# A change to a kernel

A Trainium2 kernel in raw Bass. Each change is traced through the code before it is run; then its result is given, and at the end why.

## The inputs

From the reference program:

~~~python
D_MODEL = 1024
BATCH = 1
SEQ = 256
DEPTH = 1
N_MIXERS = 4
EPS = 1e-6
CONV_WIDTH = 31
HGRN_EXPAND = 128
HGRN_HEADS = D_MODEL // HGRN_EXPAND
HGRN_CHUNK = 64
POOL_WINDOWS = (2, 4, 8, 16)
POOL_GROUPS = len(POOL_WINDOWS)
POOL_DIM = D_MODEL // POOL_GROUPS
SB_HEADS = 16
SB_HEAD_DIM = D_MODEL // SB_HEADS
SB_BLOCK = 128
MOE_GROUPS = 4
MOE_EXPERTS_PER_GROUP = 8
MOE_EXPERTS = MOE_GROUPS * MOE_EXPERTS_PER_GROUP
MOE_TOP_K = 2
MOE_HIDDEN = D_MODEL // 2
MOE_BLOCK = 128
DEPTH_2 = 2
N_A = DEPTH_2 // 2
N_B = DEPTH_2 - N_A
H_A = 16
NOPE_A = 64
ROPE_A = 32
V_A = 64
Q_LORA = 768
KV_LORA = 256
WIDTH_A = H_A * V_A
QBLOCK = 128
H_B = 16
HD_B = 64
WIDTH_B = H_B * HD_B
MOBA_BLOCK = 256
MOBA_TOPK = 3
QCHUNK = 8
THETA = 10000.0
LN_EPS = 1e-5
RMS_EPS = 1e-6
ALPHA = (2 * DEPTH_2) ** 0.25
BETA = (8 * DEPTH_2) ** (-0.25)
_drawn_inputs = setup_inputs
def setup_inputs(seed=0):
    out = dict(first_inputs(seed))
    for name, value in second_inputs(seed + 1).items():
        if name != "x":
            out[name + "_2"] = value
    return out
def setup_inputs(seed=0):
    import zlib
    import numpy as np
    out = dict(_drawn_inputs(seed))
    spreads = {}
    factors = {'ada_b': 3.007,
     'norm_mix_g': 5.403,
     'conv_b_in': 8.0,
     'conv_b_dw': 7.356,
     'conv_ln_g': 4.909,
     'conv_ln_b': 6.692,
     'moe_b_rg': 8.0,
     'moe_b_re': 8.0,
     'mla_q_norm_2': 8.0,
     'mla_kv_norm_2': 8.0}
    for name, (base, spread) in spreads.items():
        noise = np.random.default_rng([zlib.crc32(name.encode()), seed]).standard_normal(out[name].shape)
        drawn = base * np.exp(spread * noise) if base else spread * noise
        out[name] = __import__('jax').numpy.asarray(drawn.astype(out[name].dtype))
    for name, factor in factors.items():
        out[name] = (out[name] * factor).astype(out[name].dtype)
    return out
~~~

## The kernel

This version passes the check below. Parts that the changes do not touch are left out, as marked.

~~~python
from contextlib import ExitStack
import numpy as np
import concourse.bass as bass
from concourse import mybir
ALU = mybir.AluOpType
ACT = mybir.ActivationFunctionType
F32 = mybir.dt.float32
I32 = mybir.dt.int32
AX = mybir.AxisListType
P = 128
T = 256
NT = T // P
D = 1024
KD = D // P
# ... lines 15 to 64 left out
C_IDENT, C_ONES = 0, P
# ... lines 66 to 82 left out
def two_blocks(nc, A, out):
    with ExitStack() as ctx:
# ... lines 85 to 87 left out
        def sem(name):
            if name not in sems:
                sems[name] = ctx.enter_context(nc.semaphore(name))
            return sems[name]
        R0 = RING * SLOT
        R = R0 + KD * T
        arena = sb("arena", [P, R + 13312])
# ... lines 95 to 100 left out
        def area(off, k, n):
            return arena[:, off:off + k * n].rearrange("p (k n) -> p k n", k=k)
        ident = consts[:, C_IDENT:C_IDENT + P]
        ones = consts[:, C_ONES:C_ONES + P]
# ... lines 105 to 108 left out
        eps6, eps5 = der[:, 24:25], der[:, 25:26]
        pick = der[:, 0:2]
        xT = area(R0, KD, T)
        sq = area(R + 2048, KD, T)
# ... lines 113 to 118 left out
        ada_rows = arena[:, R + 1024:R + 1536]
        pool_sum = area(R + 12544, SUMS, T)
        product = area(R + 11504, PRODUCTS, T)
        y_sum = sq[:, KD - 1, :]
        std = arena[:, R + 1536:R + 1536 + T]
        h2_tok = area(R + 6432, NT, D)
        sel = area(R + 8480, NT, SLOTS_A)
        rc = arena[:, R + 9600:R + 9600 + R_COLS]
        small = arena[:, R + 10368:R + 11392]
        wr_in = arena[:, R + 11392:R + 11392 + KD * CHOICES]
        wr = wr_in.rearrange("p (k n) -> p k n", k=KD)
        brow = arena[0:1, R + 11392 + KD * CHOICES:R + 11392 + (KD + 1) * CHOICES]
        wr2 = area(R + 6144, KD, CHOICES)
        first_sel = area(R + 11392, NT, 2 * WIN)
        shift_row, shift_all = small[0:1, 940:940 + CHOICES], small[:, 900:900 + CHOICES]
        token_stats = arena[:, R + 12928:R + 12944]
# ... lines 135 to 140 stand in the diff
        first_xw = arena[:, R + 4608:R + 4608 + 2 * KD * WIN].rearrange("p (e k n) -> p e k n", e=2, k=KD)
        hid = arena[0:WIN, R + 5632:R + 5632 + HIDDEN]
        extra = R + 6144
        weighted = [area(R + 10880 + b * NT * P, NT, P) for b in range(BODY)]
        y_e = arena[:, R + 11392:R + 11904]
        turned_e = [arena[:, R + 11904 + b * 512:R + 12416 + b * 512] for b in range(BODY)]
        hid_t = [a[:, 0:KF * WIN].rearrange("p (f n) -> p f n", f=KF) for a in turned_e]
# ... lines 148 to 153 left out
        v = area(R + 4096, NT, D)
# ... lines 155 to 157 left out
        eps_var = arena[:, R + 10240:R + 10240 + T]
# ... lines 159 to 161 left out
        ac = arena[:, R + 11264:R + 11264 + A_COLS]
        std2 = arena[:, R + 12032:R + 12288]
# ... lines 164 to 167 left out
        fold = arena[:, R + 12608:R + 12608 + ROPE]
        last_stats = arena[:, R + 12640:R + 12664]
        shift = arena[:, R + 12664:R + 12664 + NT]
# ... lines 171 to 174 left out
        x_rows = area(R, NT, D)
        affine = area(KEYS * SLOT, 4, D)
# ... lines 177 to 182 left out
        def plan(name, b, readers=1, counted=1):
            use[name] = (b, fills[b], reads[b], reads[b] + readers)
            fills[b] += counted
            reads[b] += readers
# ... lines 187 to 191 left out
            plan(("glu_a", j), 2 * (j % 2))
            plan(("glu_g", j), 2 * (j % 2) + 1)
        for j in range(KD):
            plan(("conv", j), 4 + j % 4, counted=0)
        plan("late", 0, counted=0)
        for i, b in ((4, 1), (6, 2), (8, 6)):
            plan(("ada", i), b)
# ... lines 199 to 204 stand in the diff
            for t in range(NT):
                plan(("tok", t, g), banks[t], counted=int(t == 1 or g < 2), readers=0)
        plan("shift_row", 6)
        plan("shift_all", 6)
        plan("logit", 5)
        plan(("ada", 10), 1)
        plan(("mod", 10), 1)
# ... lines 212 to 219 left out
        for n in range(4):
            plan(("acc", n), 4 + n, readers=2, counted=0)
# ... lines 222 to 232 left out
        for g in range(HEADS // 4):
            plan(("kn", g), g % 4, readers=2)
        for g in range(HEADS // 4 - 1):
            plan(("qn", g), g % 2, readers=2)
            plan(("qr", g), 2 + g % 2)
        plan(("qn", 3), 6, readers=2)
        plan(("qr", 3), 7)
        for layer in (0, 1):
            if layer:
                for n in range(2):
                    for j in range(KD):
                        plan(("raw", n, j), (j + 2) % 4, readers=2)
# ... lines 245 to 262 left out
            for t in range(NT):
                for half in range(2):
                    if layer == 0:
                        plan(("back", t, half), 4 + 2 * t + half, readers=4)
        def may_fill(pe, name):
            b, _, before, _ = use[name]
            if before:
                pe.wait_ge(sem(f"bank{b}_read"), before)
            return ps[b]
        def filled(eng, name):
            b, n, _, _ = use[name]
            eng.wait_ge(sem(f"bank{b}_full"), n + 1)
            return ps[b]
        def full(name):
            return sem(f"bank{use[name][0]}_full")
        def read(name):
            return sem(f"bank{use[name][0]}_read")
        def moved(eng, name):
            b, _, _, after = use[name]
            eng.wait_ge(sem(f"bank{b}_read"), after)
# ... lines 283 to 290 left out
        def rows_of(i):
            return arena[:, R + 4608:R + 5120] if i == 10 else ada_rows
        def side_rows(c):
            return ada_rows[:, c % 4 * P:(c % 4 + 1) * P]
        def whole(s, n=SLOT):
            return arena[:, s * SLOT:s * SLOT + n]
# ... lines 297 to 386 left out
        def _(sp):
# ... lines 388 to 394 left out
            sp.dma_start(arena[:, R0:R0 + half_x], A["x_columns"][:, 0:half_x]).then_inc(sem("x_low"), 16)
            sp.dma_start(arena[:, R0 + half_x:R], A["x_columns"][:, half_x:]).then_inc(sem("x_high"), 16)
# ... lines 397 to 478 left out
        def _(pool):
# ... lines 480 to 609 left out
            for t in range(NT):
                x = x_rows[:, t, SPLIT:D]
                pool.wait_ge(sem("right_normed"), t + 1)
                pool.tensor_tensor(x, x, affine[:, 2, SPLIT:D], ALU.mult).then_inc(sem("right_step"), 1)
                pool.wait_ge(sem("right_step"), t + 1)
                pool.tensor_tensor(x, x, affine[:, 3, SPLIT:D], ALU.add).then_inc(sem("out_right"), 1)
        @block.scalar
        def _(act):
            def norm_std(name, n, eps):
                bank = filled(act, name)
                to = std if name in ("ms1", "var1", "ms2") else std2
                act.activation(to, bank[:, 0:T], ACT.Sqrt, bias=eps, scale=1.0 / n).then_inc(read(name), 1)
# ... lines 622 to 625 left out
            act.activation(iota_down[:, 0:1], eps6, ACT.Sqrt)
            for j in range(SQUARED):
                act.wait_ge(sem("x_low" if j < KD // 2 else "x_high"), 16)
                act.activation(sq[:, j, :], xT[:, j, :], ACT.Square).then_inc(sem("squared0"), 1)
# ... lines 630 to 633 left out
            norm_std("ms1", D, eps6)
            for c in range(KD):
# ... lines 636 to 638 left out
                if c % 2 == 0:
                    act.wait_ge(sem("a1_ready"), c + 1)
                    act.activation(h[:, c, :], h[:, c, :], ACT.Identity, bias=mod[:, c:c + 1],
                                   scale=a1[:, c:c + 1]).then_inc(sem("h_even"), 1)
            def sigmoid(j):
# ... lines 644 to 646 left out
                act.activation(sg[:, j % 4, :], bank[:, 0:T], ACT.Sigmoid, bias=col("conv_b_in", KD + j)) \
# ... lines 648 to 653 left out
            def products(j, first, last):
                moved(act, ("glu_a", j))
                for i in range(first, min(last, POOL_TAPS[j])):
# ... lines 657 to 659 left out
                    act.activation(product[:, m % PRODUCTS, :], u[:, j, w:w + T], ACT.Copy,
                                   scale=col("conv_w_dw", w * KD + j)).then_inc(sem("product_ready"), 1)
# ... lines 662 to 673 left out
            convolved(5)
            ada_row(6, 2, 2)
            convolved(6)
            act.wait_ge(sem("sums_used"), KD)
            bank = ps[use["late"][0]]
            act.activation(y[:, LAST, :], bank[:, 0:T], ACT.Copy).then_inc(read("late"), 1)
            act.activation(std[:, 0:1], eps6, ACT.Sqrt)
# ... lines 681 to 687 stand in the diff
                    .then_inc(sem("act_ready"), 1)
            filled(act, ("mod", 4))
            ada_row(8, 0, 2)
            act.wait_ge(sem("act_ready"), KD)
            act.dma_start(rc, A["k_route"]).then_inc(sem("route_in"), 16)
            act.dma_start(brow, A["router_bias"]).then_inc(sem("router_in"), 16)
            act.dma_start(wr_in, A["w_router"][0]).then_inc(sem("router_in"), 16)
# ... lines 695 to 699 left out
            for g in range(3):
                if g == 1:
                    act.activation(std_tok[:, 0:1], eps6, ACT.Sqrt)
# ... lines 703 to 707 left out
            act.activation(std_tok, square_sums, ACT.Sqrt, bias=eps6, scale=1.0 / D).then_inc(sem("std_tok"), 1)
            act.wait_ge(sem("rstd_tok"), 1)
            for g in range(3):
                lo, hi = TOK_GROUPS[g]
                for t in range(NT):
                    bank = tok_bank(act, t, g)
                    act.activation(h2_tok[:, t, lo * P:hi * P], bank, ACT.Copy, scale=rstd_tok[:, t:t + 1]) \
# ... lines 715 to 720 left out
            for j in range(KD):
                name = ("first", j)
                bank = filled(act, name)
                act.activation(first_xw[:, :, j, :], bank[:, 0:2 * WIN].rearrange("p (e n) -> p e n", e=2), ACT.Identity,
                               bias=mod[:, 24 + j:25 + j], scale=a2[:, j:j + 1]).then_inc(read(name), 1)
            def gathered(half, j):
                name = ("gather", half, j)
                bank = filled(act, name)
                act.activation(xg[:, j, half * T:(half + 1) * T], bank[:, 0:T], ACT.Identity,
                               bias=mod[:, 24 + j:25 + j], scale=a2[:, j:j + 1]).then_inc(read(name), 1)
# ... lines 731 to 761 left out
            for j in COMBINED:
                partly_moved(act, ("acc", j // 2), j % 2 + 1)
                act.activation(x_raw[:, j, :], xT[:, j, :], ACT.Copy, scale=col("final_g", j)).then_inc(sem("x_raw"), 1)
            for j in range(KD):
                act.activation(sq2[:, j, :], xT[:, j, :], ACT.Square).then_inc(sem("squared3"), 1)
            act.dma_start(ac, A["k_mla"]).then_inc(sem("mla_in"), 16)
            act.dma_start(arena[:, R + 12352:R + 12352 + KD * ROPE], A["w_rope"][0]).then_inc(sem("wrope_in"), 16)
            norm_std("ms3", D, eps6)
            for j in range(KQ + KKV):
                moved(act, ("cq", j))
                act.activation(sq2[:, j, :], cq[:, j, :], ACT.Square).then_inc(sem("squared5"), 1)
            def latent_std(i, name):
# ... lines 774 to 780 stand in the diff
            for j in range(KD):
                name = ("gate", 0, j)
                bank = filled(act, name)
                act.activation(gate[:, j, :], bank[:, 0:T], ACT.Silu).then_inc(read(name), 1)
                if j == 0:
                    bank = filled(act, "kfold")
                    act.activation(raw[NOPE:QK, 3, 0:T], bank[NOPE:QK, 0:T], ACT.Copy).then_inc(read("kfold"), 1)
# ... lines 788 to 814 left out
            def attention(layer):
                for n in range(PAIRS + 1):
# ... lines 817 to 827 left out
                    if n < PAIRS:
                        for i in (2 * n, 2 * n + 1):
                            b = i % 4
                            moved(act, ("s", layer, i))
                            act.activation(prob[:, b, 0:P], prob[:, b, 0:P], ACT.Exp, bias=smin[:, b, 0:1],
                                           scale=-1.0, accum_out=ssum[:, b, 0:1]).then_inc(sem("exp_done"), 1)
                            act.activation(prob[:, b, P:3 * P], prob[:, b, P:3 * P], ACT.Exp,
                                           bias=smin[:, b, 1:2], scale=-1.0, accum_out=ssum[:, b, 1:2]) \
# ... lines 836 to 843 left out
            def turned_back(t):
                name = ("back", t, 0)
                bank = filled(act, name)
                for j in range(KD // 2):
                    act.activation(xT[:, j, t * P:(t + 1) * P], bank[:, j * P:(j + 1) * P], ACT.Identity,
                                   bias=col("ln_b_2", j), scale=col("ln_g_2", j)).then_inc(read(name), 1)
            def out_norm(layer):
                for t in range(NT):
                    act.wait_ge(sem("moments_ready"), NT * layer + t + 1)
                    act.activation(stats[:, t, 14:15], stats[:, t, 13:14], ACT.Sqrt, bias=eps5) \
# ... lines 854 to 856 left out
                    else:
                        x = x_rows[:, t, SPLIT:D]
                        act.wait_ge(sem("row_shift"), t + 1)
                        act.activation(x, x, ACT.Identity, bias=shift[:, t:t + 1], scale=stats[:, t, 15:16]) \
# ... lines 861 to 881 left out
        def _(pe):
            pe.sem_inc(t_full, C_T)
            pe.wait_ge(sem("consts_in"), 16)
            def total(name, src, tiles, ready):
                bank = may_fill(pe, name)
                for k in range(tiles):
                    ready(k)
                    mm = pe.matmul(bank[:, 0:T], ones, src[:, k, :], start=(k == 0), stop=(k == tiles - 1))
                mm.then_inc(full(name), 1)
            def project(name, w, lo, m, rhs, k0=0, n=T, at=0, part=0, tiles=KD, done=True, ready=None,
# ... lines 892 to 898 left out
                if done:
                    mm.then_inc(full(name), 1)
            def ada(first, n):
                pe.wait_ge(sem("c_ready"), 1)
                bank = may_fill(pe, ("ada", first))
                ws = [slot(arrived(pe, ("ada", first + i))) for i in range(n)]
                for k in range(KD):
                    for c in range(4):
                        mm = pe.matmul(bank[32 * c:32 * c + 32, 0:2 * P], cact[:, k, :],
                                       ws[c // 2][:, k, (c % 2) * 2 * P:(c % 2 + 1) * 2 * P], start=(k == 0),
                                       stop=(k == KD - 1), skip_group_check=True)
                mm.then_inc(full(("ada", first)), 1)
            def side_products(c):
                name = ("side", c)
                bank = may_fill(pe, name)
# ... lines 914 to 919 left out
                for k in range(0, KD, 2):
                    for g in range(4):
                        mm = pe.matmul(bank[32 * g:32 * g + 32, 0:P], cact[:, k + g % 2, :],
                                       w[:, k + g % 2, g // 2 * P:(g // 2 + 1) * P], start=(k == 0), stop=(k == KD - 2),
                                       skip_group_check=True)
                mm.then_inc(full(name), 1)
            def side_columns(c):
                bank = may_fill(pe, ("pick", c))
                moved(pe, ("side", c))
                pe.wait_ge(sem("pick_ready"), 1)
                pe.matmul(bank[:, 0:2], side_rows(c), pick, start=True, stop=True).then_inc(full(("pick", c)), 1)
            def ada_columns(first, at, n, to):
                bank = may_fill(pe, ("mod", first))
                moved(pe, ("ada", first))
                for i in range(n):
                    mm = pe.transpose(bank[:, to + i * P:to + (i + 1) * P],
                                      rows_of(first)[:, (at + i) * P:(at + i + 1) * P], ident)
                mm.then_inc(full(("mod", first)), 1)
            def keep_busy(bank, n):
                for _ in range(n):
                    pe.matmul(bank[:, T:2 * T], ones, consts[:, 0:T], start=True, stop=True)
            def prime(b):
                pe.matmul(ps[b][:, 0:T], ones, consts[:, 0:T], start=True, stop=True).then_inc(sem("primed"), 1)
# ... lines 943 to 945 left out
            bank = may_fill(pe, "ms1")
            for j in range(KD):
# ... lines 948 to 951 left out
                mm = pe.matmul(bank[:, 0:T], ones, sq[:, j, :], start=(j == 0), stop=(j == KD - 1))
            mm.then_inc(full("ms1"), 1)
            first_tiles = (("glu_a", 0), ("glu_g", 0), ("glu_a", 1), ("glu_g", 1))
            def first_rows(k, tiles_):
                pe.wait_ge(sem("h_odd" if k % 2 else "h_even"), k // 2 + 1)
                w = slot(place["glu", 0])
                for name in tiles_:
# ... lines 959 to 961 left out
                    if k == KD - 1:
                        mm.then_inc(full(name), 1)
# ... lines 964 to 982 left out
            def glu(j):
                w = slot(arrived(pe, ("glu", j // 2)))
                may_fill(pe, ("glu_a", j))
                project(("glu_a", j), w, (j % 2) * P, P, h)
                may_fill(pe, ("glu_g", j))
                project(("glu_g", j), w, 256 + (j % 2) * P, P, h)
            made = [0]
            def convolve(j):
                n = PE_TAPS[j]
                if j == LAST:
                    to = may_fill(pe, "late")[:, 0:T]
# ... lines 994 to 998 left out
                for w in range(n):
                    pe.wait_ge(sem("diag_ready"), made[0] + 1)
                    mm = pe.matmul(to, diag[:, made[0] % DIAGS, :], u[:, j, w:w + T],
                                   start=(j == LAST and w == 0), stop=False, skip_group_check=True)
# ... lines 1003 to 1006 left out
            def add_sum(j):
                to = ps[use["late" if j == LAST else ("conv", j)][0]][:, 0:T]
                pe.wait_ge(sem("pool_added"), adds_through(j))
                pe.matmul(to, ident, pool_sum[:, j % SUMS, :], start=False, stop=True, skip_group_check=True) \
# ... lines 1011 to 1017 left out
            def add_to_mean(first, last):
                for k in range(first, last):
                    if k == Y_SUMMED - 1:
                        pe.wait_ge(sem("y_summed"), 2)
                        may_fill(pe, "mean1")
                    else:
                        moved(pe, ("conv", k))
                    mm = pe.matmul(ps[mean][:, 0:T], ones, y_sum if k == Y_SUMMED - 1 else y[:, k, :],
                                   start=(k == Y_SUMMED - 1), stop=(k == KD - 1))
                if last == KD:
                    mm.then_inc(full("mean1"), 1)
            convolve(4)
            ada(4, 2)
            convolve(LAST)
            convolve(5)
            ada_columns(4, 0, 2, 2 * P)
            ada(6, 2)
            convolve(6)
            add_sum(LAST)
# ... lines 1037 to 1043 stand in the diff
                may_fill(pe, ("proj1", j))
                project(("proj1", j), w, (j % 4) * P, P, h,
                        ready=(lambda k: pe.wait_ge(sem("act_ready"), k + 1)) if j == 0 else None)
            def token_major(g):
                lo, hi = TOK_GROUPS[g]
                for t in range(NT):
                    bank = may_fill(pe, ("tok", t, g)) if g < 2 or t == 0 else ps[use["tok", t, g][0]]
                    at = t * P if g == 2 else 0
                    for j in range(lo, hi):
                        moved(pe, ("proj1", j))
                        mm = pe.transpose(bank[:, at + (j - lo) * P:at + (j - lo + 1) * P], xT[:, j, t * P:(t + 1) * P],
                                          ident)
                    if g < 2 or t == 1:
                        mm.then_inc(full(("tok", t, g)), 1)
            def logits(first, last):
                bank = may_fill(pe, "logit") if first == 0 else ps[use["logit"][0]]
                pe.wait_ge(sem("wr2_ready"), 1)
                for k in range(first, last):
                    moved(pe, ("proj1", k))
                    for t in range(NT):
                        mm = pe.matmul(bank[:, t * 64:t * 64 + CHOICES], xT[:, k, t * P:(t + 1) * P], wr2[:, k, :],
                                       start=(k == t == 0), stop=(k == KD - 1), skip_group_check=True)
                if last == KD:
                    mm.then_inc(full("logit"), 1)
# ... lines 1068 to 1074 left out
            bank = may_fill(pe, "shift_row")
            for k in range(KD):
                pe.matmul(bank[0:1, 0:CHOICES], mod[:, 24 + k:25 + k], wr[:, k, :], start=(k == 0), stop=False)
            pe.matmul(bank[0:1, 0:CHOICES], ones[0:1, 0:1], brow, start=False, stop=True) \
                .then_inc(full("shift_row"), 1)
            proj1(6)
            bank = may_fill(pe, "shift_all")
            moved(pe, "shift_row")
            pe.matmul(bank[:, 0:CHOICES], ones[0:1, :], shift_row, start=True, stop=True).then_inc(full("shift_all"), 1)
# ... lines 1084 to 1088 left out
            bank = may_fill(pe, "rank")
# ... lines 1090 to 1097 left out
            pe.matmul(bank[:, 0:2 * EXPERTS], strict, small[:, 384:384 + 2 * EXPERTS], start=True, stop=False,
                      skip_group_check=True)
            pe.matmul(bank[:, EXPERTS:2 * EXPERTS], ones, picked[0], start=False, stop=True,
                      skip_group_check=True).then_inc(full("rank"), 1)
            bank = may_fill(pe, "count")
            for t in range(NT):
                mm = pe.matmul(bank[:, 0:EXPERTS], ones, picked[t], start=(t == 0), stop=(t == NT - 1))
            mm.then_inc(full("count"), 1)
            for j in range(KD):
                name = ("first", j)
                bank = may_fill(pe, name)
# ... lines 1109 to 1115 left out
                mm.then_inc(full(name), 1)
            def gather(half):
                for j in range(KD):
                    name = ("gather", half, j)
                    bank = may_fill(pe, name)
# ... lines 1121 to 1124 left out
                    mm.then_inc(full(name), 1)
            pe.wait_ge(sem("bank0_read"), BEFORE_EXPERTS[0])
            def gate_up(b, wu, wg, ready=None, ks=range(KD)):
                for k in ks:
                    if ready:
                        ready(k)
                    for half, w in ((0, wu), (1, wg)):
                        mm = pe.matmul(GU_BANK[half * WIN:(half + 1) * WIN, :], xw[b][:, k, :], w[:, k, :],
                                       start=(k == 0), stop=(k == KD - 1), skip_group_check=True)
                return mm
            def turn(b):
                for t in range(NT):
                    lo = KF * WIN + t * P
                    pe.transpose(T_BANK[:, lo:lo + P], weighted[b][:, t, :], ident)
                for f in range(KF):
                    mm = pe.transpose(T_BANK[:, f * WIN:(f + 1) * WIN], hid[:, f * P:(f + 1) * P],
                                      ident[0:WIN, 0:WIN])
                return mm
            def down(b, w, fs=range(KF)):
                for f in fs:
                    for half in range(2):
                        mm = pe.matmul(Y_BANK[half * WIN:(half + 1) * WIN, :], hid_t[b][:, f, :],
                                       w[:, f, half * 512:(half + 1) * 512], start=(f == 0), stop=(f == KF - 1),
                                       skip_group_check=True)
                return mm
            def combine(b, first=False, quarters=range(4)):
                for j in quarters:
                    for half in range(2):
                        rows_ = slice(half * WIN, (half + 1) * WIN)
                        mm = pe.matmul(ACC[2 * half + j // 2][:, (j % 2) * T:(j % 2 + 1) * T],
                                       y_e[rows_, j * P:(j + 1) * P], comb[b][rows_, :],
                                       start=(first and j % 2 == 0), stop=False, skip_group_check=True)
# ... lines 1157 to 1183 left out
            def finish(e, b, second=False, third=False):
# ... lines 1185 to 1194 left out
                w = slot(home[name], KF, D)
# ... lines 1196 to 1219 left out
            with pe.If(more):
                with pe.Fori(0, 3 * EXPERTS) as n:
# ... lines 1222 to 1226 left out
                    down(0, slot(2, KF, D)).then_inc(sem("over_down"), 1)
                    pe.wait_ge(sem("over_down_moved"), n + 1)
                    combine(0).then_inc(sem("over_done"), 1)
            def sum_of(name, at, added):
                bank = may_fill(pe, name)
                pe.wait_ge(sem("squares_added"), added)
                pe.matmul(bank[:, 0:T], ones, sq2[:, at, :], start=True, stop=True).then_inc(full(name), 1)
# ... lines 1234 to 1250 left out
            mm.then_inc(full("krope"), 1)
            sum_of("mskv", KQ, KD - 1 + KQ - 1 + KKV - 1)
            for j in range(KD):
# ... lines 1254 to 1257 left out
                if j == 0:
# ... lines 1259 to 1261 left out
                    pe.matmul(bank[NOPE:QK, 0:T], fold, raw[:, 2, 0:T], start=True, stop=True) \
                        .then_inc(full("kfold"), 1)
            w = slot(arrived(pe, "ukv"), KKV, 2048)
            wv = w.rearrange("p k (h c) -> p k h c", c=P)
            def values_a(t, n):
# ... lines 1267 to 1272 left out
                mm.then_inc(full(name), 1)
            for t in range(NT):
                values_a(t, 0)
            def pairs(name, w, heads, lo, rhs, k0, tiles, columns=(0, 1)):
# ... lines 1277 to 1283 left out
                if columns[-1] == 1:
                    mm.then_inc(full(name), 1)
# ... lines 1286 to 1289 left out
            def query_rope(g, w):
# ... lines 1291 to 1296 left out
                mm.then_inc(full(name), 1)
# ... lines 1298 to 1301 left out
            def values_b(w, lo, n):
                for i in range(lo, lo + n):
# ... lines 1304 to 1308 left out
                    if k == KD - 1:
                        mm.then_inc(full(name), 1)
            def to_rows(t, half):
# ... lines 1312 to 1315 left out
                mm.then_inc(full(name), 1)
            def out_part(layer, t, halves, ws, first, last):
                for half in halves:
# ... lines 1319 to 1325 left out
                    if last == KD:
                        mm.then_inc(full(name), 1)
            def attention(layer, q_of, k_of, ready, fill):
                ws = [slot(place["wo", layer, half]) for half in range(2)]
                def probabilities(i):
# ... lines 1331 to 1335 left out
                    mm.then_inc(full(name), 1)
                for n in range(PAIRS + 2):
                    if n < PAIRS:
# ... lines 1339 to 1344 left out
                        for c in range(2):
                            pe.matmul(banks[c][:, P:3 * P], q_of(2 * n + c)[:, P:T], k_of(2 * n + c)[:, 0:T],
                                      start=True, stop=True).then_inc(full(names[c]), 1)
# ... lines 1348 to 1357 left out
                    if n >= 2:
# ... lines 1359 to 1372 left out
                        mm.then_inc(full(name), 1)
                    if 1 <= n <= PAIRS:
                        probabilities(2 * n - 1)
            def out_layer(layer):
                ws = [slot(place["wo", layer, half]) for half in range(2)]
                out_part(layer, 0, range(2), ws, OUT_DONE, KD)
                for half in range(2):
                    if layer and half:
                        for name, lo in ((("out", 1, 1, 1), 0), ("last", T)):
# ... lines 1382 to 1385 left out
                            mm.then_inc(full(name), 1)
                        break
                    out_part(layer, 1, (half,), ws, 0, KD)
                    if layer == 0:
                        if half:
                            w = slot(arrived(pe, ("kv", 0)))
                            for j in range(EARLY):
                                may_fill(pe, ("raw", 0, j))
# ... lines 1394 to 1396 left out
            def turn_back(t):
                pe.wait_ge(sem("row_normed"), t + 1)
                for half in range(2):
                    name = ("back", t, half)
                    bank = may_fill(pe, name)
                    for j in range(4):
                        mm = pe.transpose(bank[:, j * P:(j + 1) * P],
                                          x_rows[:, t, (4 * half + j) * P:(4 * half + j + 1) * P], ident)
                    mm.then_inc(full(name), 1)
# ... lines 1406 to 1434 left out
            for n, kind in enumerate(("kv", "in")):
                for j in range(KD):
# ... lines 1437 to 1439 left out
                    if not early:
                        may_fill(pe, ("raw", n, j))
                    project(("raw", n, j), w, (j % 4) * P, P, xT[:, :, P:T] if early else xT,
                            n=P if early else T, at=P if early else 0, ready=layer_ready if n == j == 0 else None)
                if n == 0:
                    w = slot(arrived(pe, (kind, 2)))
                    for t in range(NT):
                        name = ("v2", t, 0)
                        bank = may_fill(pe, name)
# ... lines 1449 to 1451 left out
                        mm.then_inc(full(name), 1)
                    arrived(pe, (kind, 3))
                else:
                    for j in range(KD):
                        if j % 4 == 0:
                            w = slot(arrived(pe, (kind, 2 + j // 4)))
                        may_fill(pe, ("gate", 1, j))
# ... lines 1459 to 1469 left out
        def _(dve):
            steps = [0]
            def then(ins):
                steps[0] += 1
                ins.then_inc(sem("vector_step"), 1)
                dve.wait_ge(sem("vector_step"), steps[0])
            rstd_count = [0]
            def inverse(name, parked):
                moved(dve, name)
                dve.reciprocal(parked, std if name in ("ms1", "var1", "ms2") else std2) \
                    .then_inc(sem("rstd_ready"), 1)
                rstd_count[0] += 1
                dve.wait_ge(sem("rstd_ready"), rstd_count[0])
                return parked
            def rstd_of(name):
                return inverse(name, ps[use[name][0]][:, T:2 * T])
            dve.memset(eps6, EPS).then_inc(sem("eps_ready"), 1)
# ... lines 1487 to 1489 left out
            dve.tensor_tensor(pick, ident[:, 0:P:64], ident[:, 32:P:64], ALU.add).then_inc(sem("pick_ready"), 1)
            dve.wait_ge(sem("x_high"), 16)
            for j in range(SQUARED, KD):
                dve.tensor_tensor(sq[:, j, :], xT[:, j, :], xT[:, j, :], ALU.mult).then_inc(sem("squared0_right"), 1)
            rstd = rstd_of("ms1")
            dve.wait_ge(sem("par_in"), 16)
            dve.wait_ge(sem("x_low"), 16)
            def scaled(j):
                dve.tensor_tensor(h[:, j, :], xT[:, j, :], rstd, ALU.mult).then_inc(sem("x_scaled"), 1)
# ... lines 1499 to 1532 left out
            def tap(j, i):
# ... lines 1534 to 1542 left out
                else:
                    dve.wait_ge(done, taps_done[side])
                    ins = dve.scalar_tensor_tensor(out=to, in0=u[:, j, w:w + T], scalar=col("conv_w_dw", w * KD + j),
# ... lines 1546 to 1564 left out
            dve.tensor_tensor(y[:, LAST, :], bank[:, 0:T], y[:, LAST, :], ALU.add) \
                .then_inc(read(("conv", LAST)), 1)
            modulation(4)
            bank = filled(dve, "mean1")
            for j in range(KD):
                moved(dve, ("conv", j))
                dve.scalar_tensor_tensor(out=y[:, j, :], in0=bank[:, 0:T], scalar=-1.0 / D, in1=y[:, j, :],
# ... lines 1572 to 1578 stand in the diff
            for j in range(KD):
                bank = filled(dve, ("proj1", j))
                dve.scalar_tensor_tensor(out=xT[:, j, :], in0=bank[:, 0:T], scalar=mod[:, 16 + j:17 + j],
                                         in1=xT[:, j, :], op0=ALU.mult, op1=ALU.add) \
                    .then_inc(read(("proj1", j)), 1)
                if j == 4:
                    modulation(8)
                    then(dve.scalar_tensor_tensor(out=a2, in0=mod[:, 32:40], scalar=1.0,
# ... lines 1587 to 1607 left out
            dve.reciprocal(rstd_tok, std_tok).then_inc(sem("rstd_tok"), 1)
# ... lines 1609 to 1613 left out
            for t in range(NT):
                ins = dve.scalar_tensor_tensor(out=logit[:, t, :], in0=bank[:, t * 64:t * 64 + CHOICES],
# ... lines 1616 to 1622 left out
            def first_max(values, n, most, cand, picked):
                then(dve.tensor_reduce(most, values, AX.X, ALU.max))
                for t in range(NT):
                    ins = dve.scalar_tensor_tensor(out=cand[:, t, :], in0=values[:, t, :], scalar=most[:, t:t + 1],
# ... lines 1627 to 1630 left out
                then(ins)
                dve.wait_ge(sem("first_half"), first[0])
                then(dve.tensor_reduce(mn, cand, AX.X, ALU.min))
                then(dve.tensor_tensor(picked, cand, wide(mn, n), ALU.is_equal))
# ... lines 1635 to 1641 left out
            then(dve.tensor_scalar(pen, ohg, BIG, -BIG, ALU.mult, ALU.add))
            then(dve.tensor_tensor(em.rearrange("p t (g e) -> p t g e", g=GROUPS),
# ... lines 1644 to 1646 left out
            then(dve.scalar_tensor_tensor(out=em.rearrange("p t e -> p (t e)"),
# ... lines 1648 to 1658 left out
            then(dve.scalar_tensor_tensor(out=first_rank,
# ... lines 1660 to 1673 left out
            then(dve.tensor_tensor_scan(incl, ones[:, 0:EXPERTS], cnt, 0.0, ALU.mult, ALU.add))
            then(dve.tensor_tensor(start, incl, cnt, ALU.subtract))
            pos = tmp(640, NT, 32)
            then(dve.tensor_tensor(pos, ranks, start.unsqueeze(1).broadcast_to((P, NT, EXPERTS)), ALU.add))
            then(dve.tensor_tensor(flags, oh1, pos, ALU.mult))
            then(dve.tensor_reduce(small[:, S_P1:S_P1 + 2], flags, AX.X, ALU.add))
            then(dve.tensor_tensor(flags, oh2, pos, ALU.mult))
            dve.tensor_reduce(small[:, S_P2:S_P2 + 2], flags, AX.X, ALU.add).then_inc(sem("slots_known"), 1)
            dve.wait_ge(sem("slots_known"), 1)
            for t in range(NT):
                then(dve.tensor_scalar(sel[:, t, :], iota, small[:, S_P1 + t:S_P1 + t + 1], None, ALU.is_equal))
# ... lines 1685 to 1690 left out
            then(dve.tensor_reduce(gsum, tmp(80, NT, 4), AX.X, ALU.add))
            then(dve.reciprocal(gp, gsum))
            dve.wait_ge(sem("pair_exp"), 1)
            then(dve.tensor_scalar(es, small[:, 88:90], 1.0, None, ALU.add))
            then(dve.reciprocal(es, es))
            then(dve.tensor_tensor(w1, es, gp, ALU.mult))
            then(dve.tensor_tensor(w2, w1, small[:, 88:90], ALU.mult))
            for t in range(NT):
                then(dve.tensor_scalar(em[:, t, :], oh1[:, t, :], w1[:, t:t + 1], None, ALU.mult))
                then(dve.scalar_tensor_tensor(out=em[:, t, :], in0=oh2[:, t, :], scalar=w2[:, t:t + 1],
                                              in1=em[:, t, :], op0=ALU.mult, op1=ALU.add))
            then(dve.tensor_tensor(pos, pos, start.unsqueeze(1).broadcast_to((P, NT, EXPERTS)), ALU.subtract))
            then(dve.scalar_tensor_tensor(out=pos.rearrange("p t e -> p (t e)"),
                                          in0=pos.rearrange("p t e -> p (t e)"), scalar=1.0,
                                          in1=picked.rearrange("p t e -> p (t e)"), op0=ALU.add, op1=ALU.mult))
            for r in range(4):
                if r < 3:
                    then(dve.tensor_copy(small[:, P * r + 64:P * r + 128], small[:, 448:512]))
                then(dve.tensor_scalar(small[:, P * r:P * r + 64], pos.rearrange("p t e -> p (t e)"),
                                       -1.0 - WIN * r, None, ALU.add))
            row = tmp(740, 1, 132)[0:1, 0, :]
            then(dve.tensor_copy(row[:, 0:EXPERTS], start[0:1, :]))
            then(dve.memset(row[:, EXPERTS:EXPERTS + 4], 0.0))
            then(dve.tensor_reduce(row[:, EXPERTS:EXPERTS + 1], cnt[0:1, :], AX.X, ALU.max))
            for r in range(1, 4):
                lo = EXPERTS + 4 + EXPERTS * (r - 1)
                then(dve.tensor_scalar(row[:, lo:lo + EXPERTS], start[0:1, :], float(WIN * r), float(NOWHERE),
# ... lines 1718 to 1760 left out
            def normed(j):
                dve.tensor_tensor(xT[:, j, :], x_raw[:, j, :], rstd, ALU.mult).then_inc(sem("x_normed"), 1)
            latent(0)
            dve.tensor_reduce(fold, ident.rearrange("p (c n) -> p n c", c=4), AX.X, ALU.add) \
                .then_inc(sem("fold_ready"), 1)
            latent(1)
            rstd = rstd_of("ms3")
# ... lines 1768 to 1819 left out
            def query_add(g, b, first, last):
                q, turn = raw[:, b, 0:T], raw[:, b, T:2 * T]
                dve.wait_ge(sem("q_cos"), g + 1)
                for c in range(first, last):
                    part = slice(ROPE * c, ROPE * (c + 1))
                    ins = dve.tensor_tensor(qh[NOPE:QK, 4 * g + c, :], q[part], turn[part], ALU.add)
# ... lines 1826 to 1833 left out
            def lowest(layer, i, scale):
# ... lines 1835 to 1839 left out
                dve.tensor_tensor_reduce(out=prob[:, b, 0:P], in0=bank[:, 0:P], in1=mask[:, P:T],
                                         scale=-scale, scalar=3e38, op0=ALU.add, op1=ALU.min,
                                         accum_out=smin[:, b, 0:1]).then_inc(sem("scores_part"), 1)
                dve.wait_ge(sem("scores_part"), HEADS * layer + i + 1)
                dve.tensor_tensor_reduce(out=prob[:, b, P:3 * P], in0=bank[:, P:3 * P], in1=mask,
                                         scale=-scale, scalar=3e38, op0=ALU.add, op1=ALU.min,
                                         accum_out=smin[:, b, 1:2]).then_inc(read(name), 1)
            def attention(layer, scale):
                for n in range(PAIRS + 3):
# ... lines 1849 to 1860 left out
                    if layer == 0:
# ... lines 1862 to 1868 left out
                        elif n == 6:
                            name = ("rows", 1, 1)
                            bank = filled(dve, name)
                            dve.tensor_copy(x_rows[:, 1, 512:D], bank[:, :]).then_inc(read(name), 1)
# ... lines 1873 to 1878 left out
            def values(layer, t):
                name = ("v2" if layer else "v1", t, 1)
                bank = filled(dve, name)
                dve.tensor_copy(v[:, t, 512:D], bank[:, :]).then_inc(read(name), 1)
# ... lines 1883 to 1896 left out
            def out_norm(layer):
                for t in range(NT):
# ... lines 1899 to 1920 left out
                    dve.reciprocal(stats[:, t, 15:16], stats[:, t, 14:15]).then_inc(sem("row_inverse"), 1)
# ... lines 1922 to 1947 left out
            for n in range(2):
                for j in range(KD):
# ... lines 1950 to 1952 left out
                    for lo in range(0, P, half_hd):
                        to = lo + half_hd if lo % HD == 0 else lo - half_hd
                        ins = dve.tensor_tensor(turned[to:to + half_hd, j, :], bank[lo:lo + half_hd, 0:T],
# ... lines 1956 to 2040 left out
~~~

## The check

Each version is built for the chip and then run in the instruction-level simulator with its race detector on. The run must end, and the outputs must be finite and agree with the reference within bounds. A version can fail by a data race, a semaphore race, a deadlock, NaN or inf, wrong values, a read of memory that it has not written, or a refusal by the build. The simulator fills memory that was never written with NaN and refuses most reads of bytes that still belong to an earlier tile.

## Change 1, to the kernel above

~~~diff
--- before.py
+++ after.py
@@ -135,6 +135,8 @@
         squares, square_sums, std_tok, rstd_tok = (token_stats[:, 0:6].rearrange("p (t g) -> p t g", t=NT), token_stats[:, 8:10],
                                                    token_stats[:, 10:12], token_stats[:, 12:14])
         waste = area(R + 2048, NT, D)
+        token_var, token_rstd = arena[:, R + 13296:R + 13298], arena[:, R + 13300:R + 13302]
+        rstd_diag = area(R, NT, P)
         iota_down = arena[:, R + 1792:R + 1792 + EXPERTS]
         xg = area(R, KD, PADDED)
         xw = [area(R + 4608 + b * KD * WIN, KD, WIN) for b in range(BODY)]
@@ -199,6 +201,7 @@
             plan(("mod", i), b)
         plan("mean1", 4, readers=0)
         plan("var1", 5)
+        plan("rstd1", 5, readers=0)
         for j in range(KD):
             plan(("proj1", j), j % 2)
         for g, banks in enumerate(((2, 3), (4, 7), (0, 0))):
@@ -681,7 +684,8 @@
             for j in range(KD):
                 act.wait_ge(sem("centred1"), j + 1)
                 act.activation(sq[:, j, :], y[:, j, :], ACT.Square).then_inc(sem("squared1"), 1)
-            norm_std("var1", D, eps6)
+            bank = filled(act, "var1")
+            act.activation(token_var, bank[:, 0:NT], ACT.Sqrt, bias=eps6, scale=1.0 / D).then_inc(read("var1"), 1)
             for j in range(KD):
                 act.wait_ge(sem("normed1"), j + 1)
                 act.activation(h[:, j, :], y[:, j, :], ACT.Silu, bias=col("conv_ln_b", j)) \
@@ -774,7 +778,7 @@
                 act.wait_ge(sem("latent_var"), i + 1)
                 act.activation(std2, ps[use[name][0]][:, T:2 * T], ACT.Sqrt).then_inc(read(name), 1)
             latent_std(0, "msq")
-            act.wait_ge(sem("rstd_ready"), 4)
+            act.wait_ge(sem("rstd_ready"), 3)
             latent_std(1, "mskv")
             bank = filled(act, "krope")
             act.activation(raw[:, 2, 0:T], bank[:, 0:T], ACT.Copy).then_inc(read("krope"), 1)
@@ -1037,7 +1041,19 @@
             add_to_mean(Y_SUMMED - 1, 6)
             add_to_mean(6, KD)
             ada_columns(6, 2, 2, 2 * P)
-            total("var1", sq, KD, lambda k: pe.wait_ge(sem("squared1"), k + 1))
+            bank = may_fill(pe, "var1")
+            for k in range(KD):
+                pe.wait_ge(sem("squared1"), k + 1)
+                for t in range(NT):
+                    mm = pe.matmul(bank[:, t:t + 1], sq[:, k, t * P:(t + 1) * P], ones[:, 0:1], start=(k == t == 0),
+                                   stop=(k == KD - 1), skip_group_check=True)
+            mm.then_inc(full("var1"), 1)
+            bank = may_fill(pe, "rstd1")
+            for t in range(NT):
+                pe.wait_ge(sem("rstd_diag"), t + 1)
+                mm = pe.matmul(bank[:, t * P:(t + 1) * P], ones, rstd_diag[:, t, :], start=(t == 0),
+                               stop=(t == NT - 1), skip_group_check=True)
+            mm.then_inc(full("rstd1"), 1)
             ada(8, 2)
             def proj1(j):
                 w = slot(arrived(pe, ("proj1", j // 4)))
@@ -1572,7 +1588,12 @@
                                          op0=ALU.mult, op1=ALU.add).then_inc(sem("centred1"), 1)
             modulation(6)
             dve.wait_ge(sem("centred1"), KD)
-            rstd = rstd_of("var1")
+            moved(dve, "var1")
+            then(dve.reciprocal(token_rstd, token_var))
+            for t in range(NT):
+                dve.tensor_scalar(rstd_diag[:, t, :], ident, token_rstd[:, t:t + 1], None, ALU.mult) \
+                    .then_inc(sem("rstd_diag"), 1)
+            rstd = filled(dve, "rstd1")[:, 0:T]
             for j in range(KD):
                 dve.scalar_tensor_tensor(out=y[:, j, :], in0=y[:, j, :], scalar=col("conv_ln_g", j), in1=rstd,
                                          op0=ALU.mult, op1=ALU.mult).then_inc(sem("normed1"), 1)
~~~

### Trace

1. The diff in order.
 - Names: `token_var` is `arena` R+13296..13298, `token_rstd` is R+13300..13302, `rstd_diag` is R..R+256.
 - Plan: `plan("rstd1", 5, readers=0)` after `var1` on bank 5.
 - ACT: `norm_std("var1", ...)`, which wrote `std`, becomes a [128, 2] Sqrt from bank 5 into `token_var`.
 - ACT: the `rstd_ready` wait goes from 4 to 3.
 - PE: `total("var1")` becomes 16 one-column matmuls, then two matmuls for `rstd1`, with the new semaphore `rstd_diag`.
 - DVE: `rstd_of("var1")` becomes a reciprocal, two diagonal builds, and a read of bank 5 columns 0:256.

2. Arithmetic of `var1`. The stationary operand is `sq[:, k, t*P:(t+1)*P]` (128 channels by 128 tokens) and the moving one is `ones[:, 0:1]`. The output is 128 partitions by one column, so `bank[:, t]` holds the sum of squares per token of tile t. At k=0, t=0 `start` is true. At k=0, t=1 it is false. Does column 1 then add to old data? The Trainium skill's PSUM page says the first flagged matmul clears the bits of the whole 2 KiB bank over the quadrants written, and an unflagged one overwrites where the bit is clear. Column 1 is overwritten at k=0 and accumulates for k=1..7; column 0 likewise. At k=7 both carry `stop`, and the last matmul increments bank 5 full. Two columns are correct, and each k waits `squared1` >= k+1 as before.

3. The ACT read. `filled(act, "var1")` waits for that fill; Sqrt with `bias=eps6`, `scale=1.0 / D` gives the same standard deviation as before, now token per partition. Shapes [128, 2] to [128, 2] agree, PSUM to SBUF is legal on ScalarE, and `read("var1")` is incremented once, matching the default `readers=1`.

4. Who else owns R+13296..13302? The arena ends at R+13312, so both names are inside. `pool_sum` starts at R+12544; with three slots it would reach exactly R+13312, though `SUMS` is left out. Suppose it covers these bytes: could a Pool write or a PE read of it still be running? `add_sum` is the PE reader. `add_to_mean` reaches every tile by `moved(pe, ("conv", k))` or `y_summed`, the means feed `centred1`, those feed `squared1`, and `var1` follows. ACT itself has `act.wait_ge(sem("sums_used"), KD)` earlier. `token_var` is written only after `var1` is full, so these sums are consumed. `token_stats`, R+12928..12944, does not meet it, and `std2` at R+12032 and `shift` at R+12664 lie away.

5. Who owns R..R+256? Printed names there are `x_rows` and `xg`, both for later stages. `ada_rows` begins at R+1024, `std` at R+1536, `sq` at R+2048. The definitions of `diag`, `sg`, `u`, `y` and `h` are left out. Were `diag` here, its readers are the `convolve` matmuls, which precede `mean1` and `var1` on PE; DVE writes after `moved(dve, "var1")`, itself after those. Were `sg` here, it is consumed in making `u`, which those same convolutions read. A live `y` or `h` tile there would be harmful, but no printed line places one so. The later `xg` writers on ACT come after routing, which follows `proj1`, which follows the two reads of `rstd_diag`.

6. DVE sequence. `moved(dve, "var1")` waits for the ACT read, so `token_var` is written. `then(dve.reciprocal(token_rstd, token_var))` increments `vector_step` and waits on it. This matters because the Trainium skill's VectorE page says a per-partition scalar read straight after its producer with no semaphore is stale; the wait is inside `then`. The t=0 and t=1 `tensor_scalar` ops take `ident` and a [128, 1] fp32 scalar, the form already used for `sel`. `rstd_diag` reaches 1, then 2. All are SBUF operands from partition 0.

7. PE sequence for `rstd1`. Does it overwrite bank 5 before ACT has read the sums? The plan gives `rstd1` a `before` that includes the `var1` reader, so `may_fill` waits for it. For t=0, ones.T times the diagonal gives every partition the inverse of token n in column n; t=1 fills columns 128..255. The t=0 start clears the bits that `var1` set, and t=1 overwrites. The wait `rstd_diag` >= t+1 has one producer, in queue order, so value 1 can only mean t=0. The result is the broadcast [128, 256] that the old code had in columns 256..511.

8. Use of `rstd`. `filled(dve, "rstd1")` waits for the second fill of the pair, since the plan adds one to bank 5's fills for each. The eight products have `y` from SBUF and one PSUM input, allowed by the PSUM page's limit of one. In-place `y`: ACT's squares of `y` are all done before `var1` is full.

9. `readers=0`: who keeps the next bank 5 fill, `logit`, from destroying `rstd1`? Its `may_fill` does not count these reads. The chain is `normed1` 8, then ACT's `act_ready` 8 after waiting `normed1` j+1, then PE's `proj1(0)` waiting `act_ready` k+1 through k=7. `logits` also does `moved(pe, ("proj1", k))`. PE cannot reach bank 5 before all eight reads end. Between them, `ada(8, 2)` uses bank 6 and `proj1` banks 0 and 1; no collision follows.

10. Could the round trip deadlock? PE waits for DVE's diagonals; DVE waits for ACT's Sqrt; ACT waits for PE's `var1`, already issued. Before it DVE runs `modulation(6)`, whose columns PE issues by `ada_columns(6, 2, 2, 2 * P)` ahead of `var1`. ACT's next wait, `normed1`, needs `rstd1`, which needs nothing later from ACT. `ada(8, 2)` is merely later, and its ACT consumer `ada_row(8, 0, 2)` comes after the activation loop. No cycle.

11. The removed increment. `inverse` raises `rstd_ready` and waits on its own Python count, so DVE adjusts itself. Formerly the sequence ms1, var1, ms3, msq gives 4 for the reciprocal that must end before `std2` is rewritten; without var1 it is 3. The body of `latent` is left out, but old 4 minus one is consistent. Another fixed `rstd_ready` wait in omitted lines cannot be ruled out from the print; none is printed. `std` loses its var1 write, and its only printed readers, ms1 and var1 reciprocals, lose var1 too; the dummy write `std[:, 0:1]` remains harmless.

12. Weighing. No hunk shows a fault: sums, broadcast, bank counts and waits agree. The riskiest new access is DVE's write of `rstd_diag` over R..R+256, closed against the convolution's users by `moved(dve, "var1")`; the bank 5 reads without a counted reader are closed by `act_ready`. What remains open is the left-out layout and any hidden `rstd_ready` constant. The forecast is that the version passes.

Verdict before the run: it passes the check (chance of passing: 85 in 100).

### Result

The version passed the check. It also gave the right result on a Trainium2 chip.

## Why change 1 passed

A near version deadlocked:

~~~text
DeadlockException: Deadlock detected!
simulate(): machine quiescent with 42 timeline(s) still parked — deadlock:
  core 0 I-1570: parked on SemWait { wait: SyncWait { sync_type: semaphore, id: 216, ant_name: Some("rstd_ready"), wait_mode: sem_ge_imm, wait_value: Some(4), wait_reg: None }, receive_overhead_ns: 4 }
  core 0 I-349: parked on SemWait { wait: SyncWait { sync_type: semaphore, id: 130, ant_name: Some("bank3_full"), wait_mode: sem_ge_imm, wait_value: Some(10), wait_reg: None }, receive_overhead_ns: 0 }
[cut]
~~~

From that version to this one:

~~~diff
--- before.py
+++ after.py
@@ -779,5 +779,5 @@
                 act.activation(std2, ps[use[name][0]][:, T:2 * T], ACT.Sqrt).then_inc(read(name), 1)
             latent_std(0, "msq")
-            act.wait_ge(sem("rstd_ready"), 4)
+            act.wait_ge(sem("rstd_ready"), 3)
             latent_std(1, "mskv")
             bank = filled(act, "krope")
~~~

The easiest place to break is far from the new matmuls: ACT's fixed wait on `rstd_ready`.

In the printed DVE code only `inverse` raises that semaphore, once per call. Replacing `rstd = rstd_of("var1")` with `then(dve.reciprocal(token_rstd, token_var))` removes one increment, because `then` counts on `vector_step`. DVE's own wait follows `rstd_count[0]` and adjusts itself. ACT's constant does not, so the line `act.wait_ge(sem("rstd_ready"), 4)` must drop by one with the call.

The near version kept 4. Its message names I-1570 parked on `rstd_ready` with `wait_value: Some(4)`, the wait ahead of `latent_std(1, "mskv")`. Likely the fourth increment was then the `mskv` reciprocal, which needs that very Sqrt, so the wait blocked its own producer. The DVE lines that take that reciprocal are not printed. I-349, parked on `bank3_full` at 10, is likely downstream. In the kernel before the change, the `var1` increment made 4 reachable.

The rule comes from the code and the message: a cumulative wait must name the count that its intended producer reaches, recounted when an earlier increment is removed.

The new data path also holds: `moved(dve, "var1")`, the `rstd_diag` waits and `filled(dve, "rstd1")` order it, and `act_ready` reaching 8 keeps the next bank 5 fill, `logit`, behind the eight `normed1` reads. A chip run of the near version was not run.

The trace in hindsight. The forecast was right. Step 11 decided it: one `rstd_ready` increment goes and the constant falls from 4 to 3, which is the very line the near version lacked. In Step 11's sequence ms1, var1, ms3, msq only the last, msq, rested on left-out DVE lines; the near run's stall at 4 and the pass at 3 support its count of three remaining increments, not that last name. Steps 4 and 5 rested on the unprinted `SUMS` and on unprinted homes of `diag`, `sg`, `y` and `h`. The pass with the race detector shows no conflict there in the simulator, and the correct chip result is separate evidence. The doubt about another stale `rstd_ready` constant is settled for hangs: the run ended.

To carry over. When a change removes a call that raises a cumulative semaphore, recount every later fixed wait on that semaphore on the other engines, since a Python-side counter corrects only the engine that uses it.
